# A change to a kernel

A Trainium2 kernel in raw Bass for eight cores. Each change is traced through the code before it is run; then its result is given, and at the end why.

## The inputs

From the reference program:

~~~python
D_MODEL = 1024
BATCH = 32
SEQ = 2048
DEPTH = 1
DEC_BATCH = 32
DEC_SEQ = 16
PAST_LEN = 2048
CHUNK = 64
LRU_WIDTH = D_MODEL // 2
ATTN_WIDTH = D_MODEL - LRU_WIDTH
HEAD_DIM = 64
N_HEADS = ATTN_WIDTH // HEAD_DIM
N_LRU_BLOCKS = 8
LRU_BLOCK = LRU_WIDTH // N_LRU_BLOCKS
CONV_WIDTH = 4
LRU_C = 8.0
LEFT_CHUNKS = 8
BAND = (LEFT_CHUNKS + 1) * CHUNK
MAX_REL = 128
D_FF = ((8 * D_MODEL // 3 + 255) // 256) * 256
IN_COLS = 2 * LRU_WIDTH + 3 * ATTN_WIDTH
EPS = 1e-6
CACHE_ROWS = min(LEFT_CHUNKS * CHUNK, PAST_LEN)
def setup_inputs(seed: int = 0) -> dict:
    key = jax.random.key(seed)
    ks = jax.random.split(key, 24)
    f32 = jnp.float32
    def nrm(k, shape, s):
        return s * jax.random.normal(k, shape, f32)
    u = jax.random.uniform(ks[14], (DEPTH, LRU_WIDTH), f32, 0.9, 0.999)
    s = u ** (1.0 / LRU_C)
    lam = jnp.log(s) - jnp.log1p(-s)
    return {
        'x_prompt': nrm(ks[0], (BATCH, SEQ, D_MODEL), 1.0),
        'x_sample': nrm(ks[1], (DEC_BATCH, DEC_SEQ, D_MODEL), 1.0),
        'state_conv': nrm(ks[2], (DEPTH, DEC_BATCH, CONV_WIDTH - 1, LRU_WIDTH), 1.0),
        'state_lru': nrm(ks[3], (DEPTH, DEC_BATCH, LRU_WIDTH), 0.5),
        'cache_k': nrm(ks[4], (DEPTH, DEC_BATCH, CACHE_ROWS, N_HEADS, HEAD_DIM), 1.0),
        'cache_v': nrm(ks[5], (DEPTH, DEC_BATCH, CACHE_ROWS, N_HEADS, HEAD_DIM), 1.0),
        'norm_mix': 1.0 + nrm(ks[6], (DEPTH, D_MODEL), 0.05),
        'w_in': nrm(ks[7], (DEPTH, D_MODEL, IN_COLS), D_MODEL ** -0.5),
        'conv_w': nrm(ks[8], (DEPTH, CONV_WIDTH, LRU_WIDTH), CONV_WIDTH ** -0.5),
        'conv_b': nrm(ks[9], (DEPTH, LRU_WIDTH), 0.02),
        'lru_wa': nrm(ks[10], (DEPTH, N_LRU_BLOCKS, LRU_BLOCK, LRU_BLOCK), LRU_BLOCK ** -0.5),
        'lru_ba': nrm(ks[11], (DEPTH, LRU_WIDTH), 0.02),
        'lru_wx': nrm(ks[12], (DEPTH, N_LRU_BLOCKS, LRU_BLOCK, LRU_BLOCK), LRU_BLOCK ** -0.5),
        'lru_bx': nrm(ks[13], (DEPTH, LRU_WIDTH), 0.02),
        'lru_lambda': lam,
        'rel_bias': nrm(ks[15], (DEPTH, N_HEADS, 2 * MAX_REL + 1), 0.1),
        'norm_lru_out': 1.0 + nrm(ks[16], (DEPTH, LRU_WIDTH), 0.05),
        'norm_attn_out': 1.0 + nrm(ks[17], (DEPTH, ATTN_WIDTH), 0.05),
        'w_out': nrm(ks[18], (DEPTH, D_MODEL, D_MODEL), D_MODEL ** -0.5),
        'norm_ffn': 1.0 + nrm(ks[19], (DEPTH, D_MODEL), 0.05),
        'w_gate': nrm(ks[20], (DEPTH, D_MODEL, D_FF), D_MODEL ** -0.5),
        'w_up': nrm(ks[21], (DEPTH, D_MODEL, D_FF), D_MODEL ** -0.5),
        'w_down': nrm(ks[22], (DEPTH, D_FF, D_MODEL), D_FF ** -0.5),
        'norm_final': 1.0 + nrm(ks[23], (D_MODEL,), 0.05),
    }
~~~

## The kernel

This version passes the check below. Parts that the changes do not touch are left out, as marked.

~~~python
import numpy as np
from contextlib import ExitStack
import concourse.bass as bass
import concourse.mybir as mybir
from concourse.bass_utils import run_bass_kernel_spmd
F32 = mybir.dt.float32
BF16 = mybir.dt.bfloat16
AF = mybir.ActivationFunctionType
ALU = mybir.AluOpType
D = 1024
LW = 512
DFF = 2816
NF = 22
INC = 2560
EPS = 1e-6
# ... lines 16 to 24 left out
B_DN = list(range(19, 25))
NBLK = 25
NFW = 5
NMW = 5
# ... lines 29 to 35 stand in the diff
    for s in range(NSEQ):
        for t in range(NT):
            tiles.append(dict(kind="p", s=s, t=t, nb=4, nr=128, ntok=512, nseg=1, L=512, last=(t == NT - 1),
                              row0=s * SEQ + t * 512, woff=(t % 2) * 512, vblk=[(4 * t + b) % 8 for b in range(4)]))
    tiles.append(dict(kind="s", s=0, t=0, nb=1, nr=NS * DSEQ, ntok=NS * DSEQ, nseg=NS, L=DSEQ, last=True, row0=0,
# ... lines 41 to 55 left out
def rounds_of(T, NS):
# ... lines 57 to 60 left out
    for i, (m, hg, kb, fst, lst) in enumerate(us):
        if fst or len(out[-1]) == 3:
            out.append([])
        out[-1].append(i)
    return out + [[]]
def plan_of(T, NS):
# ... lines 67 to 89 stand in the diff
                put(25 + 7 * sq + half, "ckx", sq, half)
                put(26 + 7 * sq + half, "ck", sq, half)
            for i in range(4):
                put((28, 30, 31, 32)[i] + 7 * sq, "att", 4 * sq + i)
            put(29 + 7 * sq, "cv", sq, 0)
            put(30 + 7 * sq, "cv", sq, 1)
# ... lines 96 to 123 stand in the diff
    dt = lambda n, s, k="ExternalInput", d=F32: nc.dram_tensor(n, s, d, kind=k).ap()
    xp = dt("x_prompt", [NSEQ * SEQ, D])
    xs = dt("x_sample", [NS * DSEQ, D])
    state_conv = dt("state_conv", [NS, 3, LW])
    state_lru = dt("state_lru", [NS, LW])
# ... lines 129 to 162 left out
    tiles = tiles_of(NSEQ, SEQ, NS, DSEQ)
    J = len(tiles)
    BLK, UN, GRP, KV, LAST = [0], [0], [0], [0], [0]
    for T in tiles:
# ... lines 167 to 173 stand in the diff
    plans = [plan_of(T, NS) for T in tiles]
# ... lines 175 to 181 stand in the diff
        fn[bank] += 1
    def take_m(key, nbank):
# ... lines 184 to 189 stand in the diff
        for s in range(NSLOTS):
            now += 1
            if p >= 2 and s < tiles[p - 2]["nb"]:
                xturn["n3", p - 2, s] = len(xturn)
            if p < J and 5 <= s < 5 + tiles[p]["nb"]:
                xload_at[p, s - 5] = now
# ... lines 196 to 203 left out
                        for b in range(tiles[j]["nb"]):
# ... lines 205 to 209 left out
            for step in mix(p, s):
                nbank = 3 if tiles[p]["kind"] == "p" else 2
# ... lines 212 to 214 left out
                elif kind == "ga":
                    take_m(("ga", p, a[0], 0), nbank)
                    take_m(("ga", p, a[0], 1), nbank)
                elif kind == "att":
                    for i in rounds[p][a[0]]:
                        take_m(("s", p, i), nbank)
                if kind in ("sq1", "sq2"):
                    xturn["t" + kind[2], p, a[0]] = len(xturn)
# ... lines 223 to 240 stand in the diff
    for sq in range(NS):
        for half in range(2):
            order += [(slot0 + (28 + 7 * (sq - 1) + half if sq else 10), 2, half, ("ck", sq, half)),
                      (slot0 + (31 + 7 * (sq - 1) + half if sq else 10), 3, half, ("cv", sq, half))]
    order = [o[3] for o in sorted(order, key=lambda o: o[:3])]
    with ExitStack() as es:
        sb = lambda n, s, d=F32: es.enter_context(nc.sbuf_tensor(n, s, d))
        sem = lambda n: es.enter_context(nc.semaphore(n))
# ... lines 249 to 251 left out
        actT = sb("actT", [128, 8, 512], BF16)
        ffnT = sb("ffnT", [128, 8, 512], BF16)
        hT = sb("hT", [128, NF, 512], BF16)
        tmp = sb("tmp", [128, 2, 4, 512])
        upre = sb("upre", [128, 4, 515])
        gbuf = sb("gbuf", [128, 4, 512])
# ... lines 258 to 260 left out
        ucb = sb("ucb", [128, 2, 512], BF16)
        y2 = sb("y2", [128, 2, 512], BF16)
        pT = sb("pT", [128, 4, 512], BF16)
        ya = sb("ya", [128, 4, 512])
        yab = sb("yab", [128, 2, 512], BF16)
        xsb = sb("xsb", [128, 2, D], BF16)
        biasT = sb("biasT", [128, 3, 8, 128], BF16)
        biasN = sb("biasN", [64, 8, 64], BF16)
        scr = sb("scr", [128, 2, 512])
        gfin = sb("gfin", [128, D])
        gw = sb("gw", [128, 2, 4, 128], BF16)
        ident = sb("ident", [128, 128], BF16)
        ones = sb("ones", [128, 2], BF16)
# ... lines 274 to 279 stand in the diff
        psM = [pp("psM%d" % i) for i in range(3)]
        psO = pp("psO")
        CW = lambda j, c: cst[:, j * 4 + c: j * 4 + c + 1]
# ... lines 283 to 288 left out
        EM05 = cst[:, 40:41]
        EP05 = cst[:, 41:42]
        CBH = cst[:, 48:56]
        with ExitStack() as es1:
# ... lines 293 to 299 left out
            u_misc, u_e0, u_e1, u_e2 = sem("u_misc"), sem("u_e0"), sem("u_e1"), sem("u_e2")
            u_stg, u_wsc = [sem("u_stg0"), sem("u_stg1")], [sem("u_wsc0"), sem("u_wsc1")]
            u_gst, u_mask, u_bn, u_id, u_half, u_lam, u_ext, u_b, u_cvt_act, u_cvt_dve = (
                sem("u_" + n) for n in ("gst", "mask", "bn", "id", "half", "lam", "ext", "b", "cvt_act", "cvt_dve"))
# ... lines 304 to 362 left out
            def _(sp):
# ... lines 364 to 407 left out
            def _(g):
# ... lines 409 to 432 left out
            def _(v):
# ... lines 434 to 453 left out
                for blk in range(NBLK):
# ... lines 455 to 457 left out
                    for k, (iv, ov, gain) in enumerate(views(blk)):
                        if not on_act(parts[blk] + k):
                            if gain is None:
                                v.tensor_copy(out=ov, in_=iv).then_inc(u_cvt_dve, 1)
                            else:
                                v.tensor_scalar(out=ov, in0=iv, scalar1=gain, scalar2=None,
                                                op0=ALU.mult).then_inc(u_cvt_dve, 1)
            @block.scalar
            def _(a):
# ... lines 467 to 470 left out
                for blk in range(NBLK):
# ... lines 472 to 474 left out
                    for k, (iv, ov, gain) in enumerate(views(blk)):
                        if on_act(parts[blk] + k):
                            a.activation(out=ov, in_=iv, func=AF.Copy,
                                         scale=1.0 if gain is None else gain).then_inc(u_cvt_act, 1)
        block = es.enter_context(nc.Block())
        s_f = [sem("f%d" % i) for i in range(NFW)]
        s_m = [sem("m%d" % i) for i in range(NMW)]
        s_x = [sem("x%d" % b) for b in range(4)]
# ... lines 483 to 489 stand in the diff
        m_filled = [sem("m_filled%d" % i) for i in range(3)]
        m_taken = [sem("m_taken%d" % i) for i in range(3)]
        p_pv, p_dn = sem("p_pv"), sem("p_dn")
        a_sq1, a_ucb, a_gsq, a_e1, a_e2, a_tg, a_sqrt, a_sqA, a_sq2, a_tanh, a_sq3, a_cv = (
# ... lines 494 to 509 stand in the diff
        def wait_filled(e, key):
            e.wait_ge(m_filled[mturn[key][0]], mturn[key][1] + 1)
        def wait_taken(e, key):
            e.wait_ge(m_taken[mturn[key][0]], mturn[key][1] + 1)
        def wait_ffilled(e, key):
            e.wait_ge(f_filled[fturn[key][0]], fturn[key][1] + 1)
        def wait_ftaken(e, key):
            e.wait_ge(f_taken[fturn[key][0]], fturn[key][1] + 1)
        def wait_xsb(e, key):
            i = xturn[key] - 2
            if i >= 0:
                old = xorder[i]
                if old[0] == "n3":
                    e.wait_ge(a_sq3, BLK[old[1]] + old[2] + 1)
# ... lines 524 to 526 left out
        def _(pe):
            def free(key):
                if mturn[key][1]:
                    pe.wait_ge(m_taken[mturn[key][0]], mturn[key][1])
                return mturn[key][0]
            def f_free(key):
                if fturn[key][1]:
                    pe.wait_ge(f_taken[fturn[key][0]], fturn[key][1])
# ... lines 535 to 547 left out
            def feed_forward(j, s):
                T = tiles[j]
                nb, nr, TS, ck = T["nb"], T["nr"], slice(0, T["ntok"]), chunk(j, s)
                if ck[0] in "gu":
# ... lines 552 to 557 left out
                    wv = fw[:, fslot[j, "gu", f] % NFW, :].rearrange("p (g k c) -> p g k c", g=2, k=8)
# ... lines 559 to 563 left out
                else:
                    _, half, c = ck
# ... lines 566 to 570 left out
                    wv = w.rearrange("p (k c) -> p k c", c=512)
                    for b in range(nb):
# ... lines 573 to 575 left out
                        for kf in (2 * c, 2 * c + 1):
                            i = pe.matmul(psF[t][0:nr, :], lhsT=hT[:, kf, b * 128:b * 128 + nr], rhs=wv[:, kf % 4, :],
                                          start=(kf == 0), stop=(kf == NF - 1))
                        if c == 10:
                            i.then_inc(f_filled[t], 1)
                        elif b == nb - 1 and c % 2:
# ... lines 582 to 588 stand in the diff
                    m_loaded(p, "in", m // 2)
                wv = mw[:, mslot[p, "in", m // 2] % NMW, :].rearrange("p (a k c) -> p a k c", a=2, k=8)
                t = free(("in", p, m))
                for k in range(8):
                    i = pe.matmul(psM[t][:, TS], lhsT=wv[:, m % 2, k, :], rhs=actT[:, k, TS], start=(k == 0), stop=(k == 7))
                i.then_inc(m_filled[t], 1)
            def rows(p, T, which, b):
# ... lines 596 to 600 left out
                for k in range(8):
                    wv = mw[:, mslot[p, which, k // 4] % NMW, :].rearrange("p (k c) -> p k c", k=4)
# ... lines 603 to 605 left out
            def gates(p, T, c):
                TS = slice(0, T["ntok"])
# ... lines 608 to 621 left out
            def scores(p, T, u):
                m, hg, kb, _, _ = units[p][u]
# ... lines 624 to 642 left out
                                  skip_group_check=True)
                i.then_inc(m_filled[t], 1)
            def values(p, T, u):
# ... lines 646 to 656 stand in the diff
                        pe.wait_ge(a_cv, 4 * m + kb + 1)
                wait_taken(pe, ("s", p, u))
                ov = o[:, 0:260].rearrange("p (h d) -> p h d", h=4)
                for jj in range(4):
                    i = pe.matmul(ov[0:w, jj, :], lhsT=pT[0:nk, (UN[p] + u) % 4, jj * w:(jj + 1) * w],
                                  rhs=vext[0:nk, vb, hg * 4 + jj, 0:65], start=(fst and jj == 0), stop=(lst and jj == 3),
                                  skip_group_check=True)
                i.then_inc(p_pv, 1)
            def attention(p, T, i):
                if i == 0:
# ... lines 667 to 674 stand in the diff
                for u in rounds[p][i]:
                    if T["kind"] == "s" and u % 8 == 0 and u < 8 * NS:
                        for half in range(2):
                            wait_taken(pe, ("ck", p, u // 8, half))
                    scores(p, T, u)
            def y_transposes(p, T, b):
                nr = T["nr"]
                pe.wait_ge(d_yab, BLK[p] + b + 1)
# ... lines 683 to 687 left out
            def out(p, T, b, half):
                nr = T["nr"]
                if b == 0 and half == 0:
                    pe.wait_ge(d_yl, 4 * p + 4)
                    for i in range(4):
                        m_loaded(p, "out", i)
                if half == 0:
                    wait_taken(pe, ("tA", p, b))
# ... lines 696 to 703 stand in the diff
                    if p:
                        feed_forward(p - 1, s)
                    for kind, *a in mix(p, s):
                        T = tiles[p]
                        if kind == "t1":
# ... lines 709 to 728 left out
        def _(a):
            def feed_forward(j, s):
                ck, TS = chunk(j, s), slice(0, tiles[j]["ntok"])
# ... lines 732 to 738 left out
            def square3(j, b):
                nr, q = tiles[j]["nr"], xturn["n3", j, b] % 2
# ... lines 741 to 743 left out
                a.activation(out=xsb[0:nr, q, :], in_=X[0:nr, j % 2, b, :], func=AF.Square,
                             accum_out=st[0:nr, SS3 + b:SS3 + b + 1]).then_inc(a_sq3, 1)
            def square1(p, T, b):
                nr, q = T["nr"], xturn["t1", p, b] % 2
                a.wait_ge(s_x[b], 16 * (p + 1))
                wait_xsb(a, ("t1", p, b))
                a.activation(out=xsb[0:nr, q, :], in_=X[0:nr, p % 2, b, :], func=AF.Square,
                             accum_out=st[0:nr, SS1 + b:SS1 + b + 1]).then_inc(a_sq1, 1)
            def evict(key, dst, n, nr, b):
                if b % 2 == 0:
                    t = bank(key)
                    wait_filled(a, key)
                    a.activation(out=dst[:, :, b * 128:b * 128 + nr], in_=bf8(t)[:, 0:n, 0:nr],
                                 func=AF.Copy).then_inc(m_taken[t], 1)
            def project(p, T, m):
                TS, c, t = slice(0, T["ntok"]), m % 4, bank(("in", p, m))
                wait_filled(a, ("in", p, m))
                if m < 4:
                    if p:
# ... lines 763 to 773 stand in the diff
                    a.activation(out=qT[64:128, 2 * c + 1, TS], in_=psM[t][64:128, TS],
                                 func=AF.Copy).then_inc(m_taken[t], 1)
                else:
                    a.activation(out=kT[:, c, T["woff"]:T["woff"] + T["ntok"]], in_=psM[t][:, TS],
                                 func=AF.Copy).then_inc(m_taken[t], 1)
            def rows(p, T, which, b):
                nr, t = T["nr"], bank((which, p, b))
                wait_filled(a, (which, p, b))
                if which == "v":
                    i = a.activation(out=vext[0:nr, T["vblk"][b], :, 0:64],
                                     in_=psM[t][0:nr, :].rearrange("p (h d) -> p h d", h=8), func=AF.Copy)
# ... lines 785 to 798 stand in the diff
                if c >= 2:
                    wait_filled(a, ("ga", p, c - 2, 1))
                a.activation(out=ucb[:, c % 2, TS], in_=V(T, c, 4), func=AF.Copy).then_inc(a_ucb, 1)
            def gelu_square(p, T, c):
                TS = slice(0, T["ntok"])
# ... lines 804 to 811 stand in the diff
                a.activation(out=V(T, c, 1), in_=V(T, c, 1), func=AF.Tanh).then_inc(a_tg, 1)
            def gates(p, T, c):
                TS = slice(0, T["ntok"])
                tr, ti = bank(("ga", p, c, 0)), bank(("ga", p, c, 1))
                wait_filled(a, ("ga", p, c, 0))
                a.wait_ge(d_gl, 4 * p + c + 1)
                a.activation(out=V(T, c, 1), in_=psM[tr][:, TS], func=AF.Tanh, bias=HBA(c),
                             scale=0.5).then_inc(m_taken[tr], 1)
                wait_filled(a, ("ga", p, c, 1))
                if 4 * p + c - 1 > 0:
                    a.wait_ge(d_scan, 4 * p + c - 1)
                a.activation(out=V(T, c, 2), in_=psM[ti][:, TS], func=AF.Tanh, bias=HBX(c),
                             scale=0.5).then_inc(m_taken[ti], 1)
                wait_taken(a, ("ga", p, c, 0))
# ... lines 826 to 828 left out
            def root(p, T, c):
# ... lines 830 to 873 left out
                wait_xsb(a, ("t2", p, b))
# ... lines 875 to 878 left out
                    if p >= 2 and s < tiles[p - 2]["nb"]:
# ... lines 880 to 920 left out
        def _(v):
            def feed_forward(j, s):
                T, ck, TS = tiles[j], chunk(j, s), slice(0, tiles[j]["ntok"])
# ... lines 924 to 934 left out
                elif ck[0] == "d" and ck[2] == 10:
                    half = ck[1]
                    for b in range(nb):
# ... lines 938 to 940 left out
                        v.tensor_tensor(out=xh, in0=psF[t][0:nr, :], in1=xh, op=ALU.add).then_inc(f_taken[t], 1)
            def final(j, b):
                nr = tiles[j]["nr"]
                v.wait_ge(g_r3, BLK[j] + b + 1)
                v.scalar_tensor_tensor(out=X[0:nr, j % 2, b, :], in0=X[0:nr, j % 2, b, :], scalar=st[0:nr, R3 + b:R3 + b + 1],
                                       in1=gfin[0:nr, :], op0=ALU.mult, op1=ALU.mult).then_inc(d_y, 1)
            def scale(key, rcol, ready, at, done, par, nr, b):
                v.wait_ge(ready, at)
                v.tensor_scalar(out=xsb[0:nr, xturn[key] % 2, :], in0=X[0:nr, par, b, :],
                                scalar1=st[0:nr, rcol + b:rcol + b + 1], scalar2=None, op0=ALU.mult).then_inc(done, 1)
            def evict(key, dst, n, nr, b):
                if b % 2:
                    t = bank(key)
                    wait_filled(v, key)
                    v.tensor_copy(out=dst[:, :, b * 128:b * 128 + nr], in_=bf8(t)[:, 0:n, 0:nr]).then_inc(m_taken[t], 1)
            def conv(p, T, c):
                L = T["L"]
                V4 = seg(T, V(T, c, 4))
                wait_taken(v, ("in", p, c))
                if T["kind"] == "s":
                    v.wait_ge(s_state, 16 * (4 * NS + 4))
# ... lines 962 to 974 stand in the diff
                for i, k in enumerate((2, 1, 0)):
                    v.wait_ge(d_cv, n + i + 1)
                    v.scalar_tensor_tensor(out=V4, in0=uv(T, c)[:, :, k:k + L], scalar=CW(k, c), in1=V4, op0=ALU.mult,
                                           op1=ALU.add).then_inc(d_cv, 1)
            def gelu(p, T, c):
                TS = slice(0, T["ntok"])
                v.wait_ge(a_tg, 4 * p + c + 1)
                v.scalar_tensor_tensor(out=gbuf[:, c, TS], in0=V(T, c, 1), scalar=1.0, in1=gbuf[:, c, TS], op0=ALU.add,
                                       op1=ALU.mult).then_inc(d_gl, 1)
            def gate(p, T, c):
                wait_taken(v, ("ga", p, c, 1))
                v.wait_ge(d_cv, 16 * p + 4 * c + 4)
                v.scalar_tensor_tensor(out=V(T, c, 2), in0=V(T, c, 2), scalar=1.0, in1=V(T, c, 4), op0=ALU.add,
                                       op1=ALU.mult).then_inc(d_iu, 1)
            def scan(p, T, c):
                TS = slice(0, T["ntok"])
                V1, V2, V3, V4 = (V(T, c, k) for k in (1, 2, 3, 4))
                v.wait_ge(a_sqrt, 4 * p + c + 1)
                v.wait_ge(d_iu, 4 * p + c + 1)
                v.tensor_tensor(out=V2, in0=V2, in1=V1, op=ALU.mult).then_inc(d_b, 1)
                v.wait_ge(d_b, 4 * p + c + 1)
                if p:
                    v.wait_ge(g_hp, 4 * (p - 1) + c + 1)
                for sg in range(T["nseg"]):
                    i = v.tensor_tensor_scan(out=seg(T, V4)[:, sg, :], data0=seg(T, V3)[:, sg, :],
                                             data1=seg(T, V2)[:, sg, :], initial=hprev[:, c, sg:sg + 1], op0=ALU.mult,
# ... lines 1001 to 1009 stand in the diff
                wait_filled(v, ("ssl", p, pr))
                if pr == 0:
                    v.tensor_scalar(out=st[0:nr, SL0:SL0 + nb], in0=psM[t][0:nr, 0:nb], scalar1=1.0 / LW, scalar2=EPS,
                                    op0=ALU.mult, op1=ALU.add).then_inc(m_taken[t], 1)
                else:
                    wait_taken(v, ("ssl", p, 0))
                    v.scalar_tensor_tensor(out=st[0:nr, TLC:TLC + nb], in0=psM[t][0:nr, 0:nb], scalar=1.0 / LW,
                                           in1=st[0:nr, SL0:SL0 + nb], op0=ALU.mult, op1=ALU.add).then_inc(m_taken[t], 1)
            def finish(p, T, u):
                m, hg, kb, _, lst = units[p][u]
                if not lst:
                    return
                nq, o, g = (128, psO, GRP[p] + 2 * m + hg) if T["kind"] == "p" else (64, (psO, psM[2])[hg], GRP[p] + hg)
                b = m if T["kind"] == "p" else 0
                ov = o[0:nq, 0:260].rearrange("p (h d) -> p h d", h=4)
                r = st[0:nq, RS + hg * 4:RS + hg * 4 + 4]
# ... lines 1026 to 1037 stand in the diff
                                scalar2=None, op0=ALU.mult).then_inc(d_yab, 1)
            def residual(p, T, b, half):
                nr, t = T["nr"], bank(("o", p, b, half))
                xh = X[0:nr, p % 2, b, half * 512:(half + 1) * 512]
                wait_filled(v, ("o", p, b, half))
                v.scalar_tensor_tensor(out=xh, in0=psM[t][0:nr, :], scalar=st[0:nr, RL + b:RL + b + 1], in1=xh,
                                       op0=ALU.mult, op1=ALU.add).then_inc(m_taken[t], 1)
# ... lines 1045 to 1053 left out
                    if p >= 2 and 1 <= s <= tiles[p - 2]["nb"]:
# ... lines 1055 to 1087 left out
        def _(g):
            def rsqrt(nr, ss, tc, rc, ready, at, mid, done):
                g.wait_ge(ready, at)
                g.tensor_scalar(out=st[0:nr, tc:tc + 1], in0=st[0:nr, ss:ss + 1], scalar1=1.0 / D, scalar2=EPS, op0=ALU.mult,
                                op1=ALU.add).then_inc(mid, 1)
                g.wait_ge(mid, at)
                g.tensor_tensor(out=st[0:nr, rc:rc + 1], in0=st[0:nr, tc:tc + 1], in1=EM05[0:nr, :], op=ALU.pow).then_inc(done, 1)
            def store(j, b):
                T = tiles[j]
                nr, r0 = T["nr"], T["row0"] + b * 128
                g.wait_ge(d_y, BLK[j] + b + 1)
                g.dma_start(out=(y_prompt if T["kind"] == "p" else y_sample)[r0:r0 + nr, :],
                            in_=X[0:nr, j % 2, b, :]).then_inc(s_y[b], 16)
            def history(p, T, c):
                if T["last"]:
                    wait_taken(g, ("in", p, c))
                    if T["kind"] == "s":
                        g.wait_ge(s_state, 16 * (4 * NS + 4))
                    for sg in range(T["nseg"]):
                        dst = (prompt_conv[T["s"]] if T["kind"] == "p" else sample_conv[sg])[:, c * 128:(c + 1) * 128]
                        g.dma_start(out=dst.rearrange("j p -> p j"), in_=uv(T, c)[:, sg, T["L"]:T["L"] + 3],
                                    **NCD).then_inc(s_conv[c], 16)
                if T["kind"] == "p":
                    g.wait_ge(d_cv, 16 * p + 4 * c + 4)
                    if T["last"]:
                        g.memset(upre[:, c, 0:3], 0.0).then_inc(g_hist, 1)
                    else:
# ... lines 1115 to 1127 stand in the diff
                g.tensor_scalar(out=V1, in0=V1, scalar1=C1, scalar2=C0, op0=ALU.mult, op1=ALU.add).then_inc(g_g1, 1)
                g.wait_ge(g_g1, 4 * p + c + 1)
                g.tensor_tensor(out=V1, in0=V1, in1=gbuf[:, c, 0:T["ntok"]], op=ALU.mult).then_inc(g_g2, 1)
            def after_scan(p, T, c):
                TS, nseg, L = slice(0, T["ntok"]), T["nseg"], T["L"]
# ... lines 1133 to 1141 stand in the diff
                    g.tensor_copy(out=hprev[:, c, 0:1], in_=V4[:, T["ntok"] - 1:T["ntok"]]).then_inc(g_hp, 1)
                g.wait_ge(d_yl, 4 * p + c + 1)
                if c >= 2:
# ... lines 1145 to 1151 stand in the diff
                g.tensor_tensor(out=st[0:nr, RL:RL + nb], in0=st[0:nr, TLC:TLC + nb],
# ... lines 1153 to 1170 stand in the diff
                g.memset(pT[:, U % 4, 0:256], 0.0).then_inc(g_z, 1)
            for p in range(J + 2):
                for s in range(NSLOTS):
                    if p >= 2 and s < tiles[p - 2]["nb"]:
                        n = BLK[p - 2] + s + 1
                        rsqrt(tiles[p - 2]["nr"], SS3 + s, T3C + s, R3 + s, a_sq3, n, g_t3, g_r3)
                    if p >= 2 and 1 <= s <= tiles[p - 2]["nb"]:
                        store(p - 2, s - 1)
                    for kind, *x in mix(p, s):
# ... lines 1180 to 1190 left out
                        elif kind == "rl":
                            lru_scale(p, T)
                        elif kind == "att" and T["kind"] == "s":
                            for u in rounds[p][x[0]]:
# ... lines 1195 to 1201 stand in the diff
            for b in range(4):
# ... lines 1203 to 1209 stand in the diff
                if what == "f":
                    (j, kind, *at), _, _ = f_loads[x[0]]
                    if x[0] >= NFW:
                        last = f_loads[x[0] - NFW][1]
                        if isinstance(last, int):
                            sp.wait_ge(p_dn, last)
                        else:
                            wait_ffilled(sp, last)
# ... lines 1218 to 1220 left out
                    else:
                        half, i = at
                        w = 2048 if i < 5 else 1024
                        src = wsc[B_DN[i]][:, half * w:(half + 1) * w]
# ... lines 1225 to 1231 stand in the diff
                    src = wsc[blk][:, (i % 2) * 2048:(i % 2 + 1) * 2048]
                    sp.dma_start(out=mw[:, x[0] % NMW, :], in_=src).then_inc(s_m[x[0] % NMW], 16)
                elif what == "x":
                    p, b = x
                    T = tiles[p]
                    if p >= 2:
                        sp.wait_ge(s_y[b], 16 * (p - 1))
                    r0 = T["row0"] + b * 128
                    sp.dma_start(out=X[0:T["nr"], p % 2, b, :], in_=(xp if T["kind"] == "p" else xs)[r0:r0 + T["nr"], :]
                                 ).then_inc(s_x[b], 16)
                elif what == "state":
                    for c in range(4):
                        sp.wait_ge(g_hist, 4 * (J - 1))
                        sp.wait_ge(s_conv[c], 16 * LAST[J - 1])
                        sp.wait_ge(g_hp, 4 * (J - 1))
                        for sg in range(NS):
                            sp.dma_start(out=upre[:, c, sg * 19:sg * 19 + 3],
                                         in_=state_conv[sg][:, c * 128:(c + 1) * 128].rearrange("j p -> p j"),
                                         **NCD).then_inc(s_state, 16)
                        sp.dma_start(out=hprev[:, c, 0:NS], in_=state_lru[:, c * 128:(c + 1) * 128].rearrange("s p -> p s"),
                                     **NCD).then_inc(s_state, 16)
                elif what == "ck":
# ... lines 1254 to 1256 left out
                    elif J >= 3:
                        sp.wait_ge(s_y[1 + half], 16 * (J - 2))
                    sp.dma_start(out=cstK(half), in_=cache_k[sq][half * 256:(half + 1) * 256, :].rearrange("(c p) f -> p c f", p=128)
                                 ).then_inc(s_ck[half], 16)
                elif what == "cv":
# ... lines 1262 to 1264 left out
                    elif half == 0 and J >= 3:
                        sp.wait_ge(s_y[3], 16 * (J - 2))
                    elif half == 1:
                        sp.wait_ge(d_yab, BLK[J - 1])
# ... lines 1269 to 1272 left out
def kernel(**inputs):
    NC = 8
    B, SEQ, _ = inputs["x_prompt"].shape
    DB, DSEQ, _ = inputs["x_sample"].shape
    NSEQ = B // NC
    NS = DB // NC
    key = (NSEQ, SEQ, NS, DSEQ)
    if key not in _CACHE:
# ... lines 1281 to 1312 left out
~~~

## The check

Each version is built for the chip and then run in the instruction-level simulator with its race detector on. The run must end, and the outputs must be finite and agree with the reference within bounds. A version can fail by a data race, a semaphore race, a deadlock, NaN or inf, wrong values, a read of memory that it has not written, or a refusal by the build. The simulator fills memory that was never written with NaN and refuses most reads of bytes that still belong to an earlier tile.

## Change 1, to the kernel above

~~~diff
--- before.py
+++ after.py
@@ -29,7 +29,8 @@
 NSLOTS = 66
 SS1, R1, SS2, R2, SS3, R3, SSA, SL0, RL, SCA = (0, 4, 8, 12, 16, 20, 24, 28, 32, 36)
 T1C, T2C, T3C, TAC, TLC, RS, SQL = (40, 44, 48, 52, 56, 60, 68)
-IN_ORDER = [8, 9, 10, 11, 12, 13, 14, 15, 0, 1, 4, 5, 2, 3, 6, 7]
+IN_ORDER = {"p": [0, 1, 4, 5, 2, 3, 6, 7, 8, 9, 10, 11, 12, 13, 14, 15],
+            "s": [8, 9, 10, 11, 12, 13, 14, 15, 0, 1, 4, 5, 2, 3, 6, 7]}
 def tiles_of(NSEQ, SEQ, NS, DSEQ):
     NT = SEQ // 512
     tiles = []
@@ -67,23 +68,22 @@
     plan = [[] for _ in range(NSLOTS)]
     def put(s, *step):
         plan[s].append(step)
+    prompt = T["kind"] == "p"
     for b in range(T["nb"]):
-        put(10 + b, "sq1", b)
-        put(11 + b, "xs1", b)
-        put(12 + b, "t1", b)
-    for i, m in enumerate(IN_ORDER[:8]):
-        put(16 + i, "in", m)
+        put(11 + b, "sq1", b)
+        put(12 + b, "xs1", b)
+        put(14 + b, "t1", b)
+    for i, m in enumerate(IN_ORDER[T["kind"]]):
+        put(18 + i if prompt else 16 + i + 4 * (i >= 8), "in", m)
     for b in range(T["nb"]):
-        put(24 + b, "v", b)
+        put(34 + b if prompt else 24, "v", b)
         if T["last"]:
-            put(24 + b, "k", b)
-    for i, m in enumerate(IN_ORDER[8:]):
-        put(28 + i, "in", m)
-    if T["kind"] == "p":
+            put(19 + b if prompt else 24, "k", b)
+    if prompt:
         for i in range(len(rounds_of(T, NS))):
-            put(28 + i, "att", i)
+            put(34 + i, "att", i)
         for m in range(4):
-            put(45 if m == 3 else 33 + 4 * m, "sqA", m)
+            put(39 + 4 * m, "sqA", m)
     else:
         for sq in range(NS):
             for half in range(2):
@@ -96,28 +96,29 @@
         put(54, "att", 4 * NS)
         put(55, "att", 4 * NS + 1)
         put(56, "sqA", 0)
+    l = 0 if prompt else 10
     for pr in range(2):
         for q in range(2):
             c = 2 * pr + q
-            put((29, 39)[pr] + q, "conv", c)
-            put((30, 40)[pr] + q, "ucb", c)
-            put((31, 38)[pr] + q, "gelA", c)
-            put((33, 40)[pr] + q, "gelB", c)
-            put((34, 41)[pr] + q, "ga", c)
-            put((36, 43)[pr], "root", c)
-            put((37, 44)[pr] + q, "scan", c)
-        put((40, 47)[pr], "ssl", pr)
-    put(47, "rl")
-    s = 48 if T["kind"] == "p" else 56
-    put(s, "sca")
+            put(l + (19, 29)[pr] + q, "conv", c)
+            put(l + (21, 31)[pr] + q, "ucb", c)
+            put(l + (21, 28)[pr] + q, "gelA", c)
+            put(l + (23, 30)[pr] + q, "gelB", c)
+            put(l + (24, 32)[pr] + q, "ga", c)
+            put(l + (26, 34)[pr], "root", c)
+            put(l + (27, 35)[pr] + q, "scan", c)
+        put(l + (31, 39)[pr], "ssl", pr)
+    put(l + 39, "rl")
     for b in range(T["nb"]):
-        put(s + 1 + b, "yab", b)
-        put(s + 2 + b, "tA", b)
-        put(s + 3 + b, "o", b, 0)
-        put(s + 3 + b, "o", b, 1)
-        put(s + 4 + b, "sq2", b)
-        put(s + 6 + b, "xs2", b)
-        put(s + 7 + b, "t2", b)
+        s = 39 + 4 * b if prompt else 56
+        put(s, "sca", b)
+        put(s + 1, "yab", b)
+        put(s + 2, "tA", b)
+        put(s + 3, "o", b, 0)
+        put(s + 4 if prompt else s + 3, "o", b, 1)
+        put(s + 5, "sq2", b)
+        put(s + 7, "xs2", b)
+        put(s + 8, "t2", b)
     return plan
 def build(NSEQ, SEQ, NS, DSEQ=16):
     nc = bass.Bass("TRN2", target_bir_lowering=False)
@@ -167,7 +168,7 @@
         BLK.append(BLK[-1] + T["nb"])
         UN.append(UN[-1] + len(units_of(T, NS)))
         GRP.append(GRP[-1] + (8 if T["kind"] == "p" else 2))
-        KV.append(KV[-1] + (2 * T["nb"] if T["last"] else 0))
+        KV.append(KV[-1] + (T["nb"] if T["last"] else 0))
         LAST.append(LAST[-1] + T["last"])
     units = [units_of(T, NS) for T in tiles]
     rounds = [rounds_of(T, NS) for T in tiles]
@@ -175,7 +176,7 @@
     mix = lambda p, s: plans[p][s] if p < J else []
     def chunk(j, s):
         return ("gu"[s % 2], s // 2) if s < 2 * NF else ("d", (s - 2 * NF) // 11, (s - 2 * NF) % 11)
-    fturn, mturn, xturn, fn, mn, mlast = {}, {}, {}, [0] * 4, [0] * 3, 0
+    fturn, mturn, mpos, xturn, fn, mn, mlast = {}, {}, {}, {}, [0] * 4, [0] * 3, 0
     f_loads, m_loads, now = [], [], 0
     def take_f(key, bank):
         fturn[key] = (bank, fn[bank])
@@ -184,6 +185,7 @@
         nonlocal mlast
         mlast = (mlast + 1) % nbank
         mturn[key] = (mlast, mn[mlast])
+        mpos[key] = now
         mn[mlast] += 1
     xload_at = {}
     for p in range(J + 2):
@@ -223,18 +225,18 @@
                 if kind == "ckx":
                     xturn["ck", p, a[0], a[1]] = len(xturn)
                 if kind == "in" and a[0] % 2 == 0:
-                    m_loads.append([(p, "in", a[0] // 2), ("in", p, a[0] + 1), now + 1])
+                    m_loads.append([(p, "in", a[0] // 2), ("in", p, a[0] + 1)])
                 if kind in ("v", "k") and a[0] == 0:
                     for half in range(2):
-                        m_loads.append([(p, kind, half), (kind, p, tiles[p]["nb"] - 1), now + tiles[p]["nb"] - 1])
+                        m_loads.append([(p, kind, half), (kind, p, tiles[p]["nb"] - 1)])
                 if kind == "o" and a == (0, 0):
                     for half in range(4):
-                        m_loads.append([(p, "out", half), ("o", p, tiles[p]["nb"] - 1, 1), now + tiles[p]["nb"] - 1])
+                        m_loads.append([(p, "out", half), ("o", p, tiles[p]["nb"] - 1, 1)])
     xorder = list(xturn)
     fslot = {l[0]: i for i, l in enumerate(f_loads)}
     mslot = {l[0]: i for i, l in enumerate(m_loads)}
     order = [(f_loads[i - NFW][2] if i >= NFW else 0, 1, i, ("f", i)) for i in range(len(f_loads))]
-    order += [(m_loads[i - NMW][2] if i >= NMW else 0, 0, i, ("m", i)) for i in range(len(m_loads))]
+    order += [(mpos[m_loads[i - NMW][1]] if i >= NMW else 0, 0, i, ("m", i)) for i in range(len(m_loads))]
     order += [(xload_at[p, b] if p >= 1 else 0, -1, b, ("x", p, b)) for p, b in xload_at]
     slot0 = xload_at[J - 1, 0] - 5
     order += [(slot0 + 5, -2, 0, ("state",))]
@@ -274,6 +276,7 @@
         cst = sb("cst", [128, 64])
         st = sb("st", [128, 96])
         hprev = sb("hprev", [128, 4, 4])
+        hlast = sb("hlast", [128, 4, 4])
         gains = sb("gains", [128, 3, 8])
         pp = lambda n: es.enter_context(nc.psum_tensor(n, [128, 512], F32))
         psF = [pp("psF%d" % i) for i in range(4)]
@@ -483,7 +486,7 @@
         s_y = [sem("y%d" % b) for b in range(4)]
         s_conv = [sem("conv%d" % c) for c in range(4)]
         s_lru = [sem("lru%d" % c) for c in range(4)]
-        s_kv, s_state = sem("kv"), sem("state")
+        s_k, s_v, s_state = sem("k"), sem("v"), sem("state")
         s_ck, s_cv = [sem("ck%d" % h) for h in range(2)], [sem("cv%d" % h) for h in range(2)]
         f_filled = [sem("f_filled%d" % i) for i in range(4)]
         f_taken = [sem("f_taken%d" % i) for i in range(4)]
@@ -494,16 +497,20 @@
             sem("a_" + n) for n in ("sq1", "ucb", "gsq", "e1", "e2", "tg", "sqrt", "sqA", "sq2", "tanh", "sq3", "cv"))
         d_xs1, d_cv, d_iu, d_gl, d_b, d_scan, d_yl, d_rc, d_fin, d_ssl, d_yab, d_xs2, d_y, d_ck = (
             sem("d_" + n) for n in ("xs1", "conv", "iu", "gl", "b", "scan", "yl", "rc", "fin", "ssl", "yab", "xs2", "y", "ck"))
-        g_t1, g_r1, g_hist, g_g1, g_g2, g_hp, g_y2, g_rl, g_sql, g_ta, g_sa, g_sca, g_t2, g_r2, g_t3, g_r3, g_z = (
+        g_t1, g_r1, g_hist, g_g1, g_g2, g_hp, g_y2, g_rl, g_sql, g_ta, g_sa, g_sca, g_t2, g_r2, g_t3, g_r3, g_z, g_hl = (
             sem("g_" + n) for n in ("t1", "r1", "hist", "g1", "g2", "hp", "y2", "rl", "sql", "ta", "sa", "sca", "t2",
-                                    "r2", "t3", "r3", "z"))
+                                    "r2", "t3", "r3", "z", "hl"))
         uv = lambda T, c: upre[:, c, 0:T["nseg"] * (3 + T["L"])].rearrange("p (s l) -> p s l", s=T["nseg"])
         seg = lambda T, V: V.rearrange("p (s l) -> p s l", s=T["nseg"])
         bf8 = lambda bank: psM[bank][:].bitcast(BF16).rearrange("p (k c) -> p k c", k=8)
         bank = lambda key: mturn[key][0]
         fbank = lambda key: fturn[key][0]
         V = lambda T, c, k: tmp[:, c % 2, k - 1, 0:T["ntok"]]
-        kvst = lambda which, b, nr: tmp[0:nr, 1 if which == "k" else 0, b, :]
+        yv = lambda c: gbuf[:, c, :].bitcast(BF16)[:, 0:512]
+        def kvst(T, which, b):
+            if which == "k":
+                return ya[0:T["nr"], b, :]
+            return upre[0:T["nr"], b, 3:515] if T["kind"] == "p" else ya[0:T["nr"], 3, :]
         xpar = (J - 1) % 2
         cstK = lambda half: X[:, xpar, 1 + half, :].rearrange("p (c f) -> p c f", c=2)
         cstV = lambda half: X[:, xpar, 3, :].rearrange("p (c f) -> p c f", c=2) if half == 0 else ya[:, 1:3, :]
@@ -582,7 +589,7 @@
                             i.then_inc(p_dn, 1)
             def project(p, T, m):
                 TS = slice(0, T["ntok"])
-                if m == IN_ORDER[0]:
+                if m == (8 if T["kind"] == "s" else 0):
                     for b in range(T["nb"]):
                         wait_taken(pe, ("t1", p, b))
                 if m % 2 == 0:
@@ -646,11 +653,14 @@
                 m, hg, kb, fst, lst = units[p][u]
                 if T["kind"] == "p":
                     nk, w, vb, o = 128, 128, (4 * T["t"] + m - 4 + kb) % 8, psO
-                    if fst and GRP[p] + 2 * m + hg:
-                        pe.wait_ge(d_fin, GRP[p] + 2 * m + hg)
+                    if fst:
+                        wait_taken(pe, ("v", p, m))
+                        if GRP[p] + 2 * m + hg:
+                            pe.wait_ge(d_fin, GRP[p] + 2 * m + hg)
                 else:
                     nk, w, vb, o = 128 if m < NS else 64, 64, kb, (psO, psM[2])[hg]
                     if fst:
+                        wait_taken(pe, ("v", p, 0))
                         pe.wait_ge(d_fin, GRP[p])
                         pe.wait_ge(m_taken[2], mn[2])
                     if m < NS:
@@ -667,8 +677,6 @@
                     for c in range(4):
                         wait_taken(pe, ("in", p, 8 + c))
                         wait_taken(pe, ("in", p, 12 + c))
-                    for b in range(T["nb"]):
-                        wait_taken(pe, ("v", p, b))
                 if i:
                     for u in rounds[p][i - 1]:
                         values(p, T, u)
@@ -696,8 +704,10 @@
                 t = free(("o", p, b, half))
                 for k in range(8):
                     wv = mw[:, mslot[p, "out", k // 2] % NMW, :].rearrange("p (k c) -> p k c", k=2)
-                    i = pe.matmul(psM[t][0:nr, :], lhsT=actT[:, k, b * 128:b * 128 + nr],
-                                  rhs=wv[:, k % 2, half * 512:(half + 1) * 512], start=(k == 0), stop=(k == 7))
+                    yT = yv(k) if k < 4 else actT[:, k, :]
+                    i = pe.matmul(psM[t][0:nr, :], lhsT=yT[:, b * 128:b * 128 + nr],
+                                  rhs=wv[:, k % 2, half * 512:(half + 1) * 512],
+                                  start=(k == 0), stop=(k == 7))
                 i.then_inc(m_filled[t], 1)
             for p in range(J + 1):
                 for s in range(NSLOTS):
@@ -763,11 +773,12 @@
                         a.wait_ge(g_hist, 4 * (p - 1) + c + 1)
                     if LAST[p]:
                         a.wait_ge(s_conv[c], 16 * LAST[p])
+                        a.wait_ge(s_v, 16 * KV[p])
                     a.activation(out=uv(T, c)[:, :, 3:3 + T["L"]], in_=seg(T, psM[t][:, TS]),
                                  func=AF.Copy).then_inc(m_taken[t], 1)
                 elif m < 8:
                     if p:
-                        a.wait_ge(d_yl, 4 * (p - 1) + c + 1)
+                        wait_filled(a, ("o", p - 1, tiles[p - 1]["nb"] - 1, 1))
                     a.activation(out=gbuf[:, c, TS], in_=psM[t][:, TS], func=AF.Copy).then_inc(m_taken[t], 1)
                 elif m < 12:
                     a.activation(out=qT[0:64, 2 * c, TS], in_=psM[t][0:64, TS], func=AF.Copy)
@@ -785,14 +796,12 @@
                     if not T["last"]:
                         i.then_inc(m_taken[t], 1)
                 if T["last"]:
-                    if which == "v" and b == 0 and p:
-                        a.wait_ge(d_yl, 4 * p)
-                        a.wait_ge(g_hp, 4 * p)
-                        if LAST[p]:
-                            for c in range(4):
-                                a.wait_ge(s_lru[c], 16 * LAST[p])
-                            a.wait_ge(s_kv, 16 * KV[p])
-                    a.activation(out=kvst(which, b, nr), in_=psM[t][0:nr, :], func=AF.Copy).then_inc(m_taken[t], 1)
+                    if which == "k" or T["kind"] == "s":
+                        a.wait_ge(d_yab, BLK[p])
+                    else:
+                        a.wait_ge(d_cv, 16 * p + 16)
+                        a.wait_ge(s_conv[b], 16 * (LAST[p] + T["nseg"]))
+                    a.activation(out=kvst(T, which, b), in_=psM[t][0:nr, :], func=AF.Copy).then_inc(m_taken[t], 1)
             def conv_copy(p, T, c):
                 TS = slice(0, T["ntok"])
                 a.wait_ge(d_cv, 16 * p + 4 * c + 4)
@@ -804,8 +813,6 @@
                 wait_taken(a, ("in", p, 4 + c))
                 if 4 * p + c - 1 > 0:
                     a.wait_ge(d_b, 4 * p + c - 1)
-                if T["last"] and c < 2:
-                    a.wait_ge(s_kv, 16 * KV[p + 1])
                 a.activation(out=V(T, c, 1), in_=gbuf[:, c, TS], func=AF.Square).then_inc(a_gsq, 1)
             def gelu_tanh(p, T, c):
                 a.wait_ge(g_g2, 4 * p + c + 1)
@@ -962,13 +969,6 @@
                 if 4 * p + c - 1 > 0:
                     v.wait_ge(d_yl, 4 * p + c - 1)
                     v.wait_ge(g_hp, 4 * p + c - 1)
-                if c < 2:
-                    if LAST[p]:
-                        v.wait_ge(s_lru[c + 2], 16 * LAST[p])
-                    if T["last"]:
-                        v.wait_ge(s_kv, 16 * KV[p + 1])
-                elif T["last"]:
-                    v.wait_ge(s_lru[c - 2], 16 * (LAST[p] + T["nseg"]))
                 n = 16 * p + 4 * c
                 v.tensor_scalar(out=V4, in0=uv(T, c)[:, :, 3:3 + L], scalar1=CW(3, c), scalar2=CB(c), op0=ALU.mult,
                                 op1=ALU.add).then_inc(d_cv, 1)
@@ -1001,9 +1001,7 @@
                                              op1=ALU.add)
                 i.then_inc(d_scan, 1)
                 v.wait_ge(d_scan, 4 * p + c + 1)
-                if c == 0:
-                    wait_filled(v, ("in", p, IN_ORDER[-1]))
-                v.scalar_tensor_tensor(out=actT[:, c, TS], in0=gbuf[:, c, TS], scalar=0.5, in1=V4, op0=ALU.mult,
+                v.scalar_tensor_tensor(out=yv(c)[:, TS], in0=gbuf[:, c, TS], scalar=0.5, in1=V4, op0=ALU.mult,
                                        op1=ALU.mult).then_inc(d_yl, 1)
             def sum_squares(p, T, pr):
                 nb, nr, t = T["nb"], T["nr"], bank(("ssl", p, pr))
@@ -1026,12 +1024,14 @@
                 v.wait_ge(p_pv, UN[p] + u + 1)
                 v.reciprocal(out=r, in_=ov[:, :, 64]).then_inc(d_rc, 1)
                 v.wait_ge(d_rc, g + 1)
+                if T["last"]:
+                    v.wait_ge(s_k, 16 * KV[p + 1])
                 v.tensor_tensor(out=ya[0:nq, b, hg * 256:(hg + 1) * 256].rearrange("p (h d) -> p h d", h=4),
                                 in0=ov[:, :, 0:64], in1=r.unsqueeze(2).to_broadcast([nq, 4, 64]),
                                 op=ALU.mult).then_inc(d_fin, 1)
             def scale_y(p, T, b):
                 nr = T["nr"]
-                v.wait_ge(g_sca, p + 1)
+                v.wait_ge(g_sca, BLK[p] + b + 1)
                 if b >= 2:
                     wait_filled(v, ("tA", p, b - 2))
                 v.tensor_scalar(out=yab[0:nr, b % 2, :], in0=ya[0:nr, b, :], scalar1=st[0:nr, SCA + b:SCA + b + 1],
@@ -1115,13 +1115,12 @@
                         g.tensor_copy(out=upre[:, c, 0:3], in_=upre[:, c, 512:515]).then_inc(g_hist, 1)
             def rows(p, T, which, b):
                 if T["last"]:
-                    nr = T["nr"]
                     wait_taken(g, (which, p, b))
                     if T["kind"] == "p":
                         dst = (prompt_v if which == "v" else prompt_k)[T["s"]][b * 128:(b + 1) * 128, :]
                     else:
                         dst = (sample_v if which == "v" else sample_k)[:, :]
-                    g.dma_start(out=dst, in_=kvst(which, b, nr)).then_inc(s_kv, 16)
+                    g.dma_start(out=dst, in_=kvst(T, which, b)).then_inc(s_k if which == "k" else s_v, 16)
             def gelu_poly(p, T, c):
                 V1 = V(T, c, 1)
                 g.wait_ge(a_gsq, 4 * p + c + 1)
@@ -1133,9 +1132,13 @@
                 V4 = V(T, c, 4)
                 g.wait_ge(d_scan, 4 * p + c + 1)
                 if T["last"]:
+                    if LAST[p]:
+                        g.wait_ge(s_lru[c], 16 * LAST[p])
+                    g.tensor_copy(out=hlast[:, c, 0:nseg], in_=seg(T, V4)[:, :, L - 1]).then_inc(g_hl, 1)
+                    g.wait_ge(g_hl, 4 * LAST[p] + c + 1)
                     for sg in range(nseg):
                         dst = (prompt_lru[T["s"]] if T["kind"] == "p" else sample_lru[sg])[c * 128:(c + 1) * 128]
-                        g.dma_start(out=dst.rearrange("(p o) -> p o", o=1), in_=seg(T, V4)[:, sg, L - 1:L],
+                        g.dma_start(out=dst.rearrange("(p o) -> p o", o=1), in_=hlast[:, c, sg:sg + 1],
                                     **NCD).then_inc(s_lru[c], 16)
                     g.memset(hprev[:, c, 0:1], 0.0).then_inc(g_hp, 1)
                 else:
@@ -1145,7 +1148,7 @@
                     wait_filled(g, ("ssl", p, 0))
                 elif p:
                     wait_filled(g, ("ssl", p - 1, 1))
-                g.tensor_tensor(out=y2[:, c % 2, TS], in0=actT[:, c, TS], in1=actT[:, c, TS], op=ALU.mult).then_inc(g_y2, 1)
+                g.tensor_tensor(out=y2[:, c % 2, TS], in0=yv(c)[:, TS], in1=yv(c)[:, TS], op=ALU.mult).then_inc(g_y2, 1)
             def lru_scale(p, T):
                 nb, nr = T["nb"], T["nr"]
                 wait_taken(g, ("ssl", p, 1))
@@ -1153,18 +1156,18 @@
                                 in1=EM05[0:nr, :].to_broadcast([nr, nb]), op=ALU.pow).then_inc(g_rl, 1)
                 g.tensor_tensor(out=st[0:nr, SQL:SQL + nb], in0=st[0:nr, TLC:TLC + nb],
                                 in1=EP05[0:nr, :].to_broadcast([nr, nb]), op=ALU.pow).then_inc(g_sql, 1)
-            def attention_scale(p, T):
-                nb, nr = T["nb"], T["nr"]
-                g.wait_ge(a_sqA, BLK[p] + nb)
-                g.tensor_scalar(out=st[0:nr, TAC:TAC + nb], in0=st[0:nr, SSA:SSA + nb], scalar1=1.0 / LW, scalar2=EPS,
-                                op0=ALU.mult, op1=ALU.add).then_inc(g_ta, 1)
-                g.wait_ge(g_ta, p + 1)
-                g.tensor_tensor(out=st[0:nr, SCA:SCA + nb], in0=st[0:nr, TAC:TAC + nb],
-                                in1=EM05[0:nr, :].to_broadcast([nr, nb]), op=ALU.pow).then_inc(g_sa, 1)
-                g.wait_ge(g_sa, p + 1)
+            def attention_scale(p, T, b):
+                nr, n = T["nr"], BLK[p] + b + 1
+                g.wait_ge(a_sqA, n)
+                g.tensor_scalar(out=st[0:nr, TAC + b:TAC + b + 1], in0=st[0:nr, SSA + b:SSA + b + 1], scalar1=1.0 / LW,
+                                scalar2=EPS, op0=ALU.mult, op1=ALU.add).then_inc(g_ta, 1)
+                g.wait_ge(g_ta, n)
+                g.tensor_tensor(out=st[0:nr, SCA + b:SCA + b + 1], in0=st[0:nr, TAC + b:TAC + b + 1], in1=EM05[0:nr, :],
+                                op=ALU.pow).then_inc(g_sa, 1)
+                g.wait_ge(g_sa, n)
                 g.wait_ge(g_sql, p + 1)
-                g.tensor_tensor(out=st[0:nr, SCA:SCA + nb], in0=st[0:nr, SCA:SCA + nb], in1=st[0:nr, SQL:SQL + nb],
-                                op=ALU.mult).then_inc(g_sca, 1)
+                g.tensor_tensor(out=st[0:nr, SCA + b:SCA + b + 1], in0=st[0:nr, SCA + b:SCA + b + 1],
+                                in1=st[0:nr, SQL + b:SQL + b + 1], op=ALU.mult).then_inc(g_sca, 1)
             def clear(p, u):
                 U = UN[p] + u
                 g.wait_ge(p_pv, U - 3)
@@ -1195,7 +1198,7 @@
                                 if units[p][u][0] < NS:
                                     clear(p, u)
                         elif kind == "sca":
-                            attention_scale(p, T)
+                            attention_scale(p, T, x[0])
                         elif kind == "sq2":
                             rsqrt(T["nr"], SS2 + x[0], T2C + x[0], R2 + x[0], a_sq2, BLK[p] + x[0] + 1, g_t2, g_r2)
             n_p = LAST[J - 1]
@@ -1203,7 +1206,8 @@
                 g.wait_ge(s_y[b], 16 * (J if b == 0 else J - 1))
                 g.wait_ge(s_conv[b], 16 * (n_p + NS))
                 g.wait_ge(s_lru[b], 16 * (n_p + NS))
-            g.wait_ge(s_kv, 16 * KV[J])
+            g.wait_ge(s_k, 16 * KV[J])
+            g.wait_ge(s_v, 16 * KV[J])
         @block.sync
         def _(sp):
             for what, *x in order:
@@ -1225,7 +1229,7 @@
                     w = src.shape[1]
                     sp.dma_start(out=fw[:, x[0] % NFW, 0:w], in_=src).then_inc(s_f[x[0] % NFW], 16)
                 elif what == "m":
-                    (p, kind, i), _, _ = m_loads[x[0]]
+                    (p, kind, i), _ = m_loads[x[0]]
                     if x[0] >= NMW:
                         wait_filled(sp, m_loads[x[0] - NMW][1])
                     blk = {"in": B_IN[i // 2], "v": B_INV, "k": B_INK, "out": B_OUT[i // 2 % 2]}[kind]
~~~

### Trace

1. The hunks in order.
- `IN_ORDER` becomes a dict: prompt tiles project 0..7 first, sample tiles keep the old order.
- `plan_of` shifts slots. For prompt tiles: `in` 18..33, `k` 19..22, `v` 34..37, `att` 34+i, `conv` 19,20,29,30. `sca`, `yab`, `tA` and `o` now run per block.
- `KV` counts `nb` per last tile instead of 2*nb.
- `mpos` replaces the stored slot in `m_loads` and sorts the `m` loads.
- `hlast` [128,4,4] is new, 64 bytes per partition.
- `s_kv` splits into `s_k` and `s_v`; `g_hl` is new.
- `yv(c)` is the bf16 view of `gbuf`; `kvst` stages k in `ya`, and v in `upre` (prompt) or `ya[.,3]` (sample).
- PE: project's first-tile test, `v` waits moved into `values`, `out` reads `yv`.
- ACT: project gains `s_v` and an `o` wait; `rows` has new waits; `gelu_square` loses its `s_kv` wait.
- DVE: `conv` loses the `s_lru` and `s_kv` waits; `scan` writes `yv`; `finish` waits `s_k`; `scale_y` counts blocks.
- GpSimd: `rows`, `after_scan`, the y2 product, per-block `attention_scale`, final waits.
- SP: tuple unpacking only.

2. Slots. The last prompt step is `t2` at 39+12+8 = 59; the sample one is 56+8 = 64. Both are below 66. Units per (m, hg) fall into rounds of at most 3. With five key blocks each, that is 16 rounds plus one, so `att` occupies 34..50. Block 0's last values come in att 4 (slot 38), before `sqA` at 39. Block 3's come at 50, before 51. At slot 39 the puts run sqA, ssl, rl, sca, so `g_sql` is issued before `sca` needs it.

3. Does `sq1` of block 2 (slot 13) now stand before `t1` of block 0 (slot 14), with both on the same half of `xsb`? Yes. ACT calls `wait_xsb` on ("t1",p,2), whose `old` is ("t1",p,0). The non-n3 branch is left out. If it waits for the filled count, PE reaches `t1` b=0 at slot 14 using `xs1` b=0 from slot 12, and ACT is released. The printed lines show no cycle, but the branch is unseen.

4. `m` loads in a last prompt tile are in0, k0, k1, in2, in1, in3, and so on. The release positions are 19, 22, 22, 21, 23. So the load reusing in2's slot is sorted before those reusing k0 and k1. Each load has its own buffer and semaphore (`x[0] % NMW`) and waits only for its own predecessor's matmul, so the swap does no harm. in3 is needed at 24 and released at 19.

5. `scan`: `out=yv(c)[:, TS]`, `in0=gbuf[:, c, TS]`. Element i is written at byte 2i and read at byte 4i, so an ascending pass reads ahead of its writes. There are two tensor inputs, both fp32, so no two-port mode splits the stream (the Trainium skill, VectorE page). `gelu` and the polynomial precede via `a_tg` and `d_gl`. The next tile's write to `gbuf` waits for `("o", p - 1, nb - 1, 1)` filled; that is after `d_yl` and, through ssl, after the y2 reads. Closed.

6. `hlast`: before reuse, g waits `s_lru[c]` at 16*LAST[p]. For each stream, `g_hl` at 4*LAST[p]+c+1 counts four increments per earlier last tile. The DMA now reads `hlast`, so `V4` is free once `g_hp` rises, which the retained `conv` wait covers. The removed `s_lru` waits were about `V4` and `tmp`, and nothing stages there now.

7. k staging in `ya`: ACT waits `d_yab` at BLK[p], so the previous tile's reads of `ya` are over. `finish` waits `s_k` at 16*KV[p+1] before it overwrites. For the sample, k is in `ya[.,0]` and v in `ya[.,3]`, while `cstV(1)` takes `ya[:,1:3]`, so they are disjoint.

8. v staging in `upre[0:128, b, 3:515]` on a last prompt tile. ACT waits `d_cv` at 16p+16 (all conv passes read) and `s_conv[b]` (columns 512:515 stored). The write is safe. GpSimd then issues the DMA, which increments `s_v`. Who overwrites those bytes, and does each writer wait for `s_v`?
- The next prompt tile's `project` with m<4: `a.wait_ge(s_v, 16 * KV[p])`. Covered.
- `history` memsets only columns 0:3, outside the staging. Covered.
- The `state` loads of SP: `out=upre[:, c, sg * 19:sg * 19 + 3]`. For sg = 1 that is columns 19..21, for sg = 2 38..40, for sg = 3 57..59, all inside 3:515, for c = 0..3 = b.

9. Follow the last. With NSEQ=4, NT=4, NS=4, tiles 0..15 are prompt, J=17, and tile 15 is the last prompt tile, so its v blocks are staged at slots 34..37 of p=15. SP's waits for `state` are `g_hist` ≥ 64, `s_conv[c]` ≥ 16*LAST[16] = 64, and `g_hp` ≥ 64. `g_hist` comes after conv (about slot 31), `g_hp` after the scans (36), and `s_conv` is the history store. None involves `s_v`.

10. Could another path order it? ACT's copy of v is ordered through m_taken, `values` and later PE counts that SP's `m` and `f` loads await. The DMA's read is a different matter. `s_v` reports it, and it is waited on in ACT `project` (sample m<4, slot 30 and later of p=16) and at the end of GpSimd. The `state` entry is sorted at slot0+5 with key -2, ahead of p=16's x loads. The ACT wait in p=15's `project` is for KV[15] only, which covers earlier sequences. `finish` of p=15 waits `s_k`, whose DMAs are separate.

11. Does the queue give an order? The v DMA is issued from GpSimd and the state DMA from SP. The Trainium skill's DMA page says nothing orders DMAs across the engines, and the completion semaphore is the ordering there is. So the read of `upre[:, b, 19:22]` for `prompt_v` and the state write have no ordering on any schedule. In the passing version v staged in `tmp`, so the three waits sufficed there.

12. Remaining places. `actT[:,4:8]` is written by `tA` after all PE projections, in PE order. `values` waits `v` per block, and vext block 4t+b replaces block 4t+b-8, last used by the previous tile. `SCA`, `TAC` and per-block counts use BLK[p]+b+1 consistently. `KV` matches nb per semaphore.

13. Weighing. The unordered pair in steps 8 to 11 is present regardless of schedule, even if timing usually lets the v store finish first. The unseen `wait_xsb` branch in step 3 is the only alternative, a possible hang. The forecast is a data race between the `prompt_v` store's read of `upre` and the `state` load's write.

Verdict before the run: it fails with a data race (chance of passing: 7 in 100).

### Result

The version failed with a data race.

~~~text
RaceCondition: Single-core race (core 0)
WRITE(upre) without proper synchronization with prior op READ(upre) that updates v to 208, but this WRITE only waited on v >= 192. Both are SDMA packets (numbered per (queue, engine) ring, over the whole run, in the order their producers registered them): prior is packets on SWDGE queue 0 (qPoolDynamic) engines 0,1,2,3,4,5,6,7,8,9,10,11,12,13,14,15 (#139 on engine 0); current is packets on HWDGE queue of SP (qSPDynamicHW) engines 0,1,2,3,4,5,6,7,8,9,10,11,12,13,14,15 (#891 on engine 0): different DMA queues, and nothing but a waited semaphore orders packets across queues. Remedy: wait the earl [cut]
Prior Instruction I-37819 :  PL DMACopy out=[dt.float32@prompt_v_set+786432:[[512, 128], [1, 512]]] in=[dt.float32@upre_set+3:[[2060, 128], [1, 512]]] queue=qPoolDynamic mode=Copy oob_is_err=True cce_op=AluOpType.bypass single_packet=False ant_dge_precooked=False  update:S[v]+=16
Current Instruction I-39757 :  SP DMACopy out=[dt.float32@upre_set+19:[[2060, 128], [1, 3], [1, 1]]] in=[dt.float32@state_conv_set+1536:[[1, 128], [512, 3], [1, 1]]] queue=qSPDynamicHW mode=Copy oob_is_err=True cce_op=AluOpType.bypass single_packet=False ant_dge_precooked=True  update:S[state]+=16
~~~

## Trying a fix

Step 9 found it. The `prompt_v` store reading `upre` raises `v` to 208; the `state` write at `upre+19` is ordered only after 192, the cut message says. SP needs the tile-15 total, 16*16 = 256. Waiting in the `state` branch covers every `c` and leaves the staging intact.

~~~diff
--- before.py
+++ after.py
@@ -1248,4 +1248,5 @@
                         sp.wait_ge(g_hist, 4 * (J - 1))
                         sp.wait_ge(s_conv[c], 16 * LAST[J - 1])
+                        sp.wait_ge(s_v, 16 * KV[J - 1])
                         sp.wait_ge(g_hp, 4 * (J - 1))
                         for sg in range(NS):
~~~

All sixteen prompt v stores must complete before SP writes `upre`, so each staging read is closed. The sample v store also raises `s_v`, but its x load follows `state` in SP's order, so that increment comes after the new wait. The awaited stores need only tile 15's earlier loads, so no cycle appears. The main risk is a second fault in the sample tile that the first one hid. Chance of passing: 85 in 100.

The patched version passed the check.

The pass confirms the one added `s_v` wait; the patched version was not run on a chip. It cures the fault and gives up overlap of the `state` loads, `hprev`'s included, with the last v stores. The forecast's "need only tile 15's earlier loads" is false: PE also runs `feed_forward(p - 1, s)`, on tile 14's loads. The same wait, through the later x load, orders the sample's `s_v` increment after the sixteen increments that ACT's last `s_v` wait counts; it does not put it after that wait.

## Why change 1 failed

The rule comes from the Trainium skill's DMA page and the message: the queues themselves do not order DMAs on different queues; waiting for the earlier DMA's completion semaphore before issuing the later one does. Before the change v was staged in `tmp`, so the `state` loads into `upre` shared no bytes with its stores, and their three waits were enough. A chip could therefore store conv state in `prompt_v`; not run.

The trace in hindsight. Steps 8 to 11 decided it: they name the pair, columns 19..21 and the missing `s_v`, as the message does.

One false detail is in step 10, "slot 30 and later of p=16". The sample's `put(18 + i if prompt else 16 + i + 4 * (i >= 8), "in", m)` gives 16 + 8 + 4 = 28 for m = 0, so the first such wait is at slot 28. The finding does not depend on it. Step 1 also misreports a hunk: the removed lines already put `yab`, `tA` and `o` once per block, so of these and `sca` only `sca` became per block; the others moved, four slots apart per block on prompt tiles.

Step 3 left `wait_xsb`'s unseen branch open, and step 2's "five key blocks each" rests on `units_of`, left out. The patched version passed with both unchanged, which shows no hang there in the simulator.

The trace named no second fault. It did not weigh that the sample's v store, at slot 24, can raise `s_v` before ACT's wait at slot 28 is reached.

To carry over. When staging for an outgoing DMA moves to another buffer, list every later writer of that buffer, loads issued from other queues included, and check that each is ordered after that DMA's read, as it is behind a wait for that DMA's completion semaphore, its own or one on another engine that it follows.
